# A change to a kernel

A Trainium2 kernel in raw Bass. Each change is traced through the code before it is run; then its result is given, and at the end why.

## The inputs

From the reference program:

~~~python
D_MODEL = 1024
BATCH = 1
SEQ = 512
DEPTH = 2
N_EVEN = (DEPTH + 1) // 2
N_ODD = DEPTH // 2
Q_BLOCK = 128
RMS_EPS = 1e-6
NEG_INF = -1e30
FOX_HEADS = 8
FOX_HEAD_DIM = 64
FOX_WIDTH = FOX_HEADS * FOX_HEAD_DIM
FORGET_BIAS_MEAN = 3.0
MLA_HEADS = 8
MLA_NOPE_DIM = 64
MLA_ROPE_DIM = 32
MLA_V_DIM = 64
MLA_Q_RANK = 384
MLA_KV_RANK = 256
ROPE_THETA = 10000.0
EVEN_IN_WIDTH = 3 * FOX_WIDTH + FOX_HEADS + MLA_Q_RANK + MLA_KV_RANK + MLA_ROPE_DIM
EVEN_MIX_WIDTH = FOX_WIDTH + MLA_HEADS * MLA_V_DIM
DIFF_HEADS = 8
DIFF_HEAD_DIM = 64
DIFF_V_DIM = 2 * DIFF_HEAD_DIM
ODD_IN_WIDTH = 4 * DIFF_HEADS * DIFF_HEAD_DIM + DIFF_HEADS * DIFF_V_DIM
ODD_MIX_WIDTH = DIFF_HEADS * DIFF_V_DIM
D_FF = 2816
CONV_WIDTH = 3
DEPTH_2 = 1
N_MIXERS = 2
DN_HEAD_DIM = 128
DN_HEADS = D_MODEL // DN_HEAD_DIM
DN_WIDTH = DN_HEADS * DN_HEAD_DIM
DN_CONV = 4
DN_CHUNK = 64
DN_IN = 4 * DN_WIDTH + 2 * DN_HEADS
SWA_HEAD_DIM = 64
SWA_HEADS = D_MODEL // SWA_HEAD_DIM
WINDOW = 128
def setup_inputs(seed=0):
    out = dict(first_inputs(seed))
    for name, value in second_inputs(seed + 1).items():
        if name != "x":
            out[name + "_2"] = value
    return out
def setup_inputs(seed=0):
    import zlib
    import numpy as np
    out = dict(_drawn_inputs(seed))
    spreads = {}
    factors = {'odd_lambda_k1': 2.72,
     'ffn_conv_b': 3.096,
     'norm_mix_2': 6.371,
     'norm_mlp_2': 18.443,
     'norm_final_2': 8.071,
     'dn_norm_w_2': 23.086}
    for name, (base, spread) in spreads.items():
        noise = np.random.default_rng([zlib.crc32(name.encode()), seed]).standard_normal(out[name].shape)
        drawn = base * np.exp(spread * noise) if base else spread * noise
        out[name] = jnp.asarray(drawn.astype(out[name].dtype))
    for name, factor in factors.items():
        out[name] = (out[name] * factor).astype(out[name].dtype)
    return out
~~~

## The kernel

This version passes the check below. Parts that the changes do not touch are left out, as marked.

~~~python
from contextlib import ExitStack
import numpy as np
import concourse.bass as bass
import concourse.mybir as mybir
F32 = mybir.dt.float32
F32R = mybir.dt.float32r
LOG_EXP = "natural_log_exp_and_others"
ACT = mybir.ActivationFunctionType
ALU = mybir.AluOpType
AX = mybir.AxisListType
P = 128
SEQ, DM = 512, 1024
KT = DM // P
TT = SEQ // P
H = 8
# ... lines 16 to 72 left out
    def tick(self, name, event=None, by=1):
        s = self.sem(name)
        self.count[name] += by
        if event is not None:
            assert self.open is not None or self.again or event not in self.found, event
            self.found.setdefault(event, (name, self.count[name], 0))
            if self.open is not None:
                self.open.append((event, self.count[name]))
        return s, by
    def at(self, event, i=None):
        if self.known is None:
            return self.sem("first_build"), 1
        name, value, stride = self.known[event]
        if i is None:
            return self.sem(name), value
        return self.sem(name), i * stride + value
# ... lines 89 to 99 left out
        before, self.open = dict(self.count), []
# ... lines 101 to 110 left out
def build(nc, dram, known):
    ctx = ExitStack()
    with ctx:
        ev = Events(nc, ctx, known)
        tick, at = ev.tick, ev.at
        sem = ev.sem
        place = [((nc.sbuf_base + 63) // 64) * 64]
        def sb(name, shape, dt=F32, where=None):
            size = 4 * int(np.prod(shape[1:]))
            if where is None:
                where = place[0]
                place[0] += size
            assert where + size <= nc.sbuf_usable_end, (name, where + size - nc.sbuf_usable_end)
            return nc.alloc_sbuf_tensor_at(name, shape, dt, offset=where)
# ... lines 125 to 127 left out
        hL = sb("hL", [P, KT, SEQ], F32R)
        raw = [sb(f"raw{s}", [P, SLOT]) for s in range(2)]
        wH = [sb(f"wH{s}", [P, SLOT], F32R) for s in range(2)]
        wL = [sb(f"wL{s}", [P, SLOT], F32R) for s in range(2)]
        y_at = place[0]
        y = sb("y", [P, KT, SEQ])
        const = sb("const", [P, 768])
        vec = sb("vec", [P, NVEC])
        sq_at = place[0]
        sq = sb("sq", [P, 2, SEQ])
        ss = sb("ss", [P, SEQ])
        dg = sb("dg", [P, TT, P])
        small = sb("small", [P, 64])
        stat = sb("stat", [P, 64])
        base = place[0]
        ident, ones, window = const[:, 0:P], const[:, P:2 * P], const[:, 2 * P:]
        eps = small[:, 60:61]
        rinv = dg[:].rearrange("p t n -> p (t n)")
        wide_sums = ("ffn_pre0", "ffn_pre1", "mix2", "mlp2")
        def stage(items):
            place[0] = base
            return [sb(*it) for it in items]
        xin, = stage([("xin", [P, TT, DM])])
        xout = sb("xout", [P, TT, DM], F32, base + 4 * 2 * MLP_GROUP * SEQ)
# ... lines 152 to 155 left out
        cqRaw = sb("cqRaw", [P, 5, SEQ], F32, cq_at)
        foxH, foxL = sb("foxH", [P, 4, SEQ], F32R, qF_at), sb("foxL", [P, 4, SEQ], F32R, qF_at + 4 * 4 * SEQ)
        gate_rows = sb("gate_rows", [P, SEQ], F32, qF_at + 4 * 16 * SEQ)
        rank_inverse = sb("rank_inverse", [P, 2, SEQ], F32, qF_at + 4 * 18 * SEQ)
        qM, kM = sb("qM", [P, H, SEQ], F32, h_at), sb("kM", [P, H, SEQ], F32, h_at + 4 * H * SEQ)
        mH, mL, ft = stage([("mH", [P, MLP_GROUP, SEQ], F32R), ("mL", [P, MLP_GROUP, SEQ], F32R), ("ft", [P, 8, SEQ])])
        vO, dist, probO, lamt, dH, dL, qk = stage([
            ("vO", [P, TT, DM]), ("dist", [P, SEQ]), ("probO", [P, 2, 2, 1280]), ("lamt", [P, 128]),
            ("dH", [P, H, SEQ], F32R), ("dL", [P, H, SEQ], F32R), ("qk", [P, 2, 2, SEQ])])
        qkv, S, dconst, tok, lt, dec, attnBlk, kTok = stage([
            ("qkv", [P, 24, SEQ]), ("S", [P, H, P]), ("dconst", [P, 784]), ("tok", [P, 24, 32]),
            ("lt", [P, SEQ]), ("dec", [P, SEQ]), ("attnBlk", [P, 2, 8, P]), ("kTok", [P, 2, 8, P])])
# ... lines 168 to 174 stand in the diff
        wbaH, wbaL = sb("wbaH", [P, P], F32R, kTok_at + 4 * (P + SEQ)), sb("wbaL", [P, P], F32R, kTok_at + 4 * (2 * P + SEQ))
        oH, oL = sb("oH", [P, KT, SEQ], F32R, base), sb("oL", [P, KT, SEQ], F32R, base + 4 * 16 * SEQ)
        wide_at = {"ffn0_up0": (10752, 18944), "ffn1_up0": (10752, 18944), "odd_in": (59456, 20480), "dn_qkv": (59456, 20480)}
        wide = {name: [sb(f"{name}_second{f}", [P, SLOT], F32R, base + at_) for f, at_ in enumerate(ats)] for name, ats in wide_at.items()}
        late_half = {name: [sb(f"{name}_late{f}", [P, SLOT // 2], F32R, base + at_) for f, at_ in enumerate((67648, 28672))]
                     for name in ("odd_in", "dn_qkv")}
        xT = ss
# ... lines 182 to 188 stand in the diff
        gates_raw, gates_abs, gates_log = (tok[:, m:m + 2, :].rearrange("p a b -> p (a b)").rearrange("p (k n) -> p k n", k=8)
                                       for m in (12, 14, 16))
        coef, q_floor, o_sums, o_inv = tok[:, 19, 0:8], tok[:, 20, :], tok[:, 21, :], tok[:, 22, :]
        PT = y[:].rearrange("p (a j) n -> p a j n", a=2)
        bank = [ctx.enter_context(nc.psum_tensor(f"bank{b}", [P, 512], F32)) for b in range(8)]
# ... lines 194 to 228 left out
        def part(a):
            return slice(64 * a, 64 * a + 64)
        def token_half(f):
            return slice(256 * f, 256 * f + 256)
        def chunk(n):
            return slice(64 * n, 64 * n + 64)
        def blocks(ap):
            return ap.rearrange("p (n i) -> p n i", n=8)
        def over_free(cols):
            return cols.unsqueeze(2).to_broadcast([P, 8, 64])
        def over_chunks(m):
            return m.unsqueeze(1).to_broadcast([P, 8, 64])
# ... lines 241 to 319 left out
        def _(sp):
            def load(name, n, j, s):
                w = WIDTH[name]
                sp.dma_start(raw[s][:, 0:w].unsqueeze(1),
                             dram[name].rearrange("u p c -> p u c")[:, bass.ds(j, 1), :]).then_inc(w_in[s], 16)
# ... lines 325 to 331 left out
            def features(k):
                sp.dma_start(x[:, k, :], dram["x"][:, k, :]).then_inc(*tick(f"loaded_x{k}", f"in.x{k}", 16))
            sp.dma_start(vec[:, 0:8], dram["vec"][:, 0:8]).then_inc(*tick("loaded_gain", "in.gain", 16))
# ... lines 335 to 343 left out
            sp.dma_start(raw[1][:, 0:SLOT // 2], dram["even_in"][1, :, 0:SLOT // 2]).then_inc(*tick("second_loaded", "in.second", 16))
            sp.dma_start(raw[1][:, SLOT // 2:], dram["even_in"][1, :, SLOT // 2:]).then_inc(w_in[1], 16)
            sp.dma_start(const[:], dram["const"]).then_inc(*tick("loaded_const", "in.const", 16))
            sp.dma_start(vec[:, 8:], dram["vec"][:, 8:]).then_inc(*tick("loaded_vec", "in.vec", 16))
# ... lines 348 to 371 left out
            for t in range(3):
                for half in range(2):
                    sp.wait_ge(*at(f"out.copied{t}.{half}"))
                sp.dma_start(dram["out"][t * P:(t + 1) * P, :], xout[:, t, :]).then_inc(*tick(f"stored{t}", f"out.stored{t}", 16))
# ... lines 376 to 378 left out
        def _(pe):
            mm = nc.tensor.matmul
# ... lines 381 to 500 left out
            def token_sums(tag, event, i=None):
                pe.wait_ge(*at(event, i))
                if tag in wide_sums:
                    mm(bank[6][:], ones, ss[:], start=True, stop=True).then_inc(*tick("sums_pe", f"{tag}.sum{KT - 1}"))
# ... lines 505 to 597 left out
            def pair_scores(m):
# ... lines 599 to 615 left out
                for e in range(2):
                    if g < 4:
                        q, k = qF[half(e), g, i * P:n], kF[half(e), g, 0:n]
                    else:
                        rows = slice(0, (96, P)[e])
# ... lines 621 to 623 left out
                    mm(bank[2 + e][:, 0:n], q, k, start=True, stop=True).then_inc(*tick("pair_pe", f"pair.scores{m}.{e}"))
# ... lines 625 to 645 left out
            def rank_sum(what, squares):
# ... lines 647 to 649 left out
                mm(bank[7][:], ones, squares, start=True, stop=True).then_inc(*tick("sums_pe", f"{what}.sums"))
# ... lines 651 to 845 left out
            for t, (u, tl, k) in enumerate(begin):
                diff_events(12 * 16 + t)
                if k == 0:
# ... lines 849 to 852 left out
                    else:
                        pe.wait_ge(*at(f"diff.biased{H - 1}.0.1"))
# ... lines 855 to 860 left out
            def squares_summed(what, p, out):
                pe.wait_ge(*at(f"dn.{what}sq{p}"))
                for n in range(8):
                    for e in range(2):
                        o = P * (n % 4) + 64 * e
                        last = mm(out[part(e), n:n + 1], sq[:, n // 4, o:o + 64], ones[:, 0:1], start=True, stop=True)
                last.then_inc(*tick("dn_scalar_pe", f"dn.{what}sum{p}"))
# ... lines 868 to 870 left out
            def third(tl, k):
# ... lines 872 to 875 left out
                if (tl, k) == (0, 7):
                    pe.wait_ge(*at("dn.wba"))
                    for kk in range(KT):
                        c = slice(kk * 16, kk * 16 + 16)
                        last = three(bank[7][0:16, :], (wbaH[:, c], wbaL[:, c]), (hH[:, kk, :], hL[:, kk, :]), kk == 0, kk == KT - 1)
                    last.then_inc(*tick("dn_gate_pe", "dn.ba_rows"))
                if (tl, k) == (1, 5):
                    pe.wait_ge(*at("dn.ba_scaled"))
                    for n in range(8):
                        for e in range(2):
                            last = mm(bank[6][part(e), 8 * n:8 * n + 8], rows16[0:16, chunk(n)], pick16[:, 8 * e:8 * e + 8],
                                      start=True, stop=True)
                    last.then_inc(*tick("dn_gate_pe", "dn.ba"))
                    squares_summed("k", 0, bank[7][:, 0:8])
# ... lines 890 to 904 left out
            def gates(t):
                if t == 4:
                    pe.wait_ge(*at("dn.gates"))
                    mm(bank[6][:, 64:96], prefix, tok[:, 17, :], start=True, stop=True)
                    mm(bank[6][:, 96:128], chunk_mask, tok[:, 17, :], start=True, stop=True)
                    for e in range(2):
# ... lines 911 to 923 stand in the diff
                        last = mm(bank[b][part(e), chunk(n)], key(p, e, n), (key, query)[kind](p, e, n), start=True, stop=True)
                last.then_inc(*tick("dn_prep_pe", event))
            def small(b, left, right, event):
                for n in range(8):
                    for e in range(2):
                        last = mm(bank[b][part(e), chunk(n)], left[part(e), chunk(n)], right[part(e), chunk(n)], start=True, stop=True)
                last.then_inc(*tick("dn_prep_pe", event))
            def to_tokens(p, f, kind, event):
                for n in range(4):
                    last = nc.tensor.transpose(bank[4][:, n * P:(n + 1) * P], (value if kind else keys)(p, 4 * f + n), ident)
                last.then_inc(*tick("dn_prep_pe", event))
            def prep(p, t):
                if t == 0:
                    if p == 0:
                        pe.wait_ge(evac, t0 + 6)
# ... lines 939 to 952 stand in the diff
                    pe.wait_ge(*at(f"dn.din{p}"))
                    pe.wait_ge(*at(f"dn.silu{6 * p + 3}"))
                    grams(p, 2, 1, f"dn.qk{p}")
                for rnd in range(1, 6):
                    if t == 4 + 4 * rnd:
                        pe.wait_ge(*at(f"dn.x{p}.{rnd - 1}"))
                        if rnd == 1:
                            squares_summed("q", p, bank[4][:, 0:8])
                            pe.wait_ge(*at(f"dn.attn{p}"))
                        small(2, lt, xT, f"dn.lx{p}.{rnd}")
                    if t == 6 + 4 * rnd:
                        pe.wait_ge(*at(f"dn.t{p}.{rnd}"))
                        small(3, dec, yT, f"dn.xx{p}.{rnd}")
# ... lines 966 to 971 left out
                if t == 18:
                    pe.wait_ge(*at(f"dn.kt{p}.1"))
                    pe.wait_ge(*at(f"dn.silu{6 * p + 5}"))
# ... lines 975 to 978 left out
            def scan_read(p, n):
                for e in range(2):
# ... lines 981 to 983 left out
                    mm(bank[5 + e][:, P * e:P * e + P], key_query(p, e, n), S[:, 2 * p + e, :], start=True, stop=True)\
                        .then_inc(*tick("scan_pe", f"scan.ws{p}.{n}.{e}"))
            def scan_solve(p, n):
# ... lines 987 to 991 left out
                mm(bank[5][:, 2 * P:3 * P], yBlk[:, p % 2, n, :], R, start=True, stop=True).then_inc(*tick("scan_pe", f"scan.v{p}.{n}"))
            def scan_write(p, n):
# ... lines 994 to 1001 left out
                mm(bank[6][:, 0:P], attnBlk[:, p % 2, n, :], vNew[:], start=True, stop=True).then_inc(*tick("scan_pe", f"scan.at{p}.{n}"))
# ... lines 1003 to 1096 left out
        def _(act):
            def a(out, in_, func, **kw):
                return nc.scalar.activation(out, in_, func, **kw)
# ... lines 1100 to 1125 left out
            def inverse_root(dst, src, n, log, event):
                a(dst, src, ACT.Ln, bias=eps, scale=1.0 / n).then_inc(*tick("norm_act", log))
# ... lines 1128 to 1314 left out
            act.wait_ge(*at("in.eps"))
# ... lines 1316 to 1319 left out
            act.dma_start(rope[:], dram["rope"]).then_inc(*tick("loaded_rope", "in.rope", 16))
            def gate_bias(g):
# ... lines 1322 to 1325 left out
                act.dma_start(cB[:, g % 2, :, :], dram["gate_rows"][2 * g:2 * g + 2, :].unsqueeze(0).to_broadcast([P, 2, SEQ]))\
                    .then_inc(*tick(f"gate_loaded{g}", f"gate.bias{g}", 16))
            act.wait_ge(*at("gate.min"))
            gate_log = prob[0:H, 0, 0:512]
            a(gate_log, misc[0:H, :], ACT.Abs, bias=v("b_forget")[0:H, :]).then_inc(*tick("gate_act", "gate.abs"))
# ... lines 1331 to 1333 left out
            a(gate_log, gate_log, ACT.Ln, bias=1.0).then_inc(*tick("gate_act", "gate.ln"))
            act.wait_ge(*at("gate.rows"))
            act.dma_start(dram["gate_rows"], gate_rows[0:H, :]).then_inc(*tick("gate_stored", "gate.stored", 16))
# ... lines 1337 to 1362 left out
            for t in range(34, 240):
# ... lines 1364 to 1370 left out
                if 146 <= t < 162 and t % 2 == 0:
# ... lines 1372 to 1374 left out
                    if l == 0:
                        act.wait_ge(*at("rope.key"))
                        for e in range(2):
                            rows = slice(64 * (1 - e), 64 * (1 - e) + 32)
# ... lines 1379 to 1406 left out
                if t == 188:
                    act.wait_ge(*at("rope.sin1"))
                    a(small[:, 8:9], eps, ACT.Copy).then_inc(evac, TILES["even_ukv"] + TILES["even_uq"])
# ... lines 1410 to 1445 left out
            act.dma_start(dist[:], dram["dist"]).then_inc(*tick("loaded_dist", "in.dist", 16))
# ... lines 1447 to 1465 left out
            def diff_root(p):
                act.wait_ge(*at(f"diff.mean{2 * p + 1}"))
                a(small[:, 16:24], small[:, 8:16], ACT.Ln, bias=eps, scale=1.0 / P).then_inc(*tick("diff_act", f"diff.log{p}"))
# ... lines 1469 to 1499 left out
            act.dma_start(wba[:], dram["wba"]).then_inc(*tick("loaded_wba", "in.wba", 16))
            act.dma_start(dconst[:], dram["dconst"]).then_inc(*tick("loaded_dconst", "in.dconst", 16))
# ... lines 1502 to 1505 left out
            a(identD[:], ident, ACT.Copy)
            a(maskD[:], dconst[:, 256:320], ACT.Copy).then_inc(*tick("dn_gate_act", "dn.masks"))
            def tap3(l):
                evacuated("dn_qkv", l)
                if l >= 2:
                    act.wait_ge(*at(f"dn.silu{l - 2}"))
                a(y[:, l % 2, :], y[:, 2 + l % 2, :], ACT.Copy, scale=conv_col(3, l)).then_inc(*tick("dn_conv_act", f"dn.tap3.{l}"))
            def silu(l):
                act.wait_ge(*at(f"dn.tap0.{l}"))
                a(home(l), blocks(y[:, l % 2, :]), ACT.Silu).then_inc(*tick("dn_conv_act", f"dn.silu{l}"))
# ... lines 1516 to 1518 left out
            def squares_of(what, p, kind, *clear):
                act.wait_ge(*at(f"dn.silu{6 * p + 2 * kind + 1}"))
                for event in clear:
                    act.wait_ge(*at(event))
                a(sq[:].rearrange("p a (n e i) -> p (a n) e i", n=4, e=2), quarters(p)[:, :, 1:3] if kind == 0 else quarters(p)[:, :, 0:4:3],
# ... lines 1524 to 1530 stand in the diff
                for e in range(2):
                    last = a(key_size[part(1 - e), 8 * p:8 * p + 8], lnss[part(e), p, :], ACT.Exp, scale=0.5)
                last.then_inc(*tick("dn_scalar_act", f"dn.size{p}"))
                a(expo[:, p, 1, :], expo[:, p, 1, :], ACT.Exp).then_inc(*tick("dn_scalar_act", f"dn.expo{p}"))
# ... lines 1535 to 1540 stand in the diff
                act.wait_ge(*at("dn.expabs"))
                a(gates_abs, gates_abs, ACT.Ln, bias=1.0).then_inc(*tick("dn_gate_act", "dn.ln"))
            def gates(t):
                if t == 5:
                    act.wait_ge(*at("dn.base"))
                    for e in range(2):
                        last = a(gl[:, e::2, :], bank[6][:, 256 + 32 * e:288 + 32 * e].rearrange("p (q n) -> p q n", q=4), ACT.Exp)
                    last.then_inc(*tick("dn_gate_act", "dn.totals"))
                    a(tok[:, 2, :], tok[:, 1, :], ACT.Exp).then_inc(*tick("dn_gate_act", "dn.egc"))
# ... lines 1550 to 1556 stand in the diff
                else:
                    act.wait_ge(*at(f"dn.din{p - 1}"))
                for e in range(2):
# ... lines 1560 to 1568 stand in the diff
                        act.wait_ge(*at(f"dn.k{p}.{f}"))
                        a(kTok[:, p % 2, 4 * f:4 * f + 4, :], bank[4][:].rearrange("p (n d) -> p n d", n=4), ACT.Copy)\
                            .then_inc(*tick("dn_prep_act", f"dn.kt{p}.{f}"))
            def scan(p, n):
                if n == 0:
                    act.wait_ge(*at(f"dn.expo{p}"))
                act.wait_ge(*at(f"scan.v{p}.{n}"))
                for e in range(2):
                    last = a(vBlk[part(e), e, :], bank[5][part(e), 2 * P:3 * P], ACT.Copy, scale=expo[part(e), p, 1, n:n + 1])
                last.then_inc(*tick("scan_act", f"scan.vd{p}.{n}"))
                a(vNew[:], bank[5][:, 2 * P:3 * P], ACT.Copy).then_inc(*tick("scan_act", f"scan.vn{p}.{n}"))
            def scan_read(p, n):
                act.wait_ge(*at(f"scan.ws{p}.{n}.1"))
                for e in range(2):
                    rows = part(e)
                    a(output(p, n)[rows, :], bank[5 + e][rows, P * e:P * e + P], ACT.Copy, scale=tok[rows, 2, 8 * p + n:8 * p + n + 1])\
# ... lines 1585 to 1591 stand in the diff
                a(o_half(oH, p, f), z_half(p, f), ACT.Copy).then_inc(*tick("dn_back_act", f"dn.hi{p}.{f}"))
            hi_early("dn_qkv", 3)
            for l in (0, 1):
                tap3(l)
            for l in (0, 1):
                silu(l)
            squares_of("k", 0, 0)
            for l in (2, 3):
                tap3(l)
            silu(2)
            softplus()
            key_norm(0)
            tap3(4)
            silu(3)
            for t in range(208 + len(out_begin)):
                for p, n in scans_at(t, 0):
                    scan_read(p, n)
# ... lines 1609 to 1615 stand in the diff
                        gate_rows_in(p)
                for p in range(4):
                    prep(p, t - prep_slot(p))
                for l in range(4, 24):
                    if t == conv_slot(l) + 1 and l > 4:
                        tap3(l)
                    if t == conv_slot(l) + (8 if l > 4 else 14):
                        silu(l)
                for l in range(8):
# ... lines 1625 to 1635 stand in the diff
                for cols, _, slot, (p, f) in roots:
                    if t == slot:
                        act.wait_ge(*at(f"dn.var{p}.{f}"))
                        nc.scalar.preload_act_table_set(LOG_EXP)
                        a(o_inv[:, cols], o_inv[:, cols], ACT.Ln, scale=1.0 / P).then_inc(*tick("dn_scalar_act", f"dn.log{p}.{f}"))
# ... lines 1641 to 1708 left out
            act.dma_start(dram["out"][3 * P:4 * P, :], xout[:, 3, :]).then_inc(*tick("stored3", "out.stored3", 16))
        @block.vector
        def _(dve):
            tt, ts, stt = nc.vector.tensor_tensor, nc.vector.tensor_scalar, nc.vector.scalar_tensor_tensor
            def chain(ins, name, event, i=None):
                ins.then_inc(*tick(name, event))
                dve.wait_ge(*at(event, i))
# ... lines 1716 to 1768 left out
            def half_summed(name, f):
# ... lines 1770 to 1772 left out
                tt(ss[:, cols], ss[:, cols], sq[:, 0, cols], ALU.add).then_inc(*tick("tail_sums_dve", f"{name}.ss6.{f}"))
            def post_pre(prev, down, post, tag, name):
# ... lines 1775 to 1779 left out
                def added(k, cols, event):
                    dve.wait_ge(*at(f"{post}.t{event}"))
                    tt(x[:, k, cols], x[:, k, cols], y[:, k, cols], ALU.add).then_inc(*tick("norm_dve", f"{post}.x{event}"))
# ... lines 1783 to 1837 left out
            def tile_out(name, i, a_, mode, t0=0):
# ... lines 1839 to 1841 left out
                if mode != "y":
                    done(name, i * 4 + a_)
                    dst = (x if mode[0] == "x" else y)[:, bass.ds(i * 4 + (a_ + t0), 1), :]
                    tt(dst, dst, bank[a_][:].unsqueeze(1), ALU.add).then_inc(evac, 1)
# ... lines 1846 to 1849 left out
                tt(ss[:], ss[:], sq[:, a_ % 2, :], ALU.add).then_inc(*tick("sums_dve", f"{tag}.ss"))
# ... lines 1851 to 1855 left out
            def normed_out(name, down, following):
# ... lines 1857 to 1862 left out
                for l in range(6):
                    if down:
                        lo_of(l + 1, cols=WIDTH[name])
                        done(name, l)
                        tt(y[:, l, :], y[:, l, :], bank[l % 4][:], ALU.add).then_inc(evac, 1)
# ... lines 1868 to 1871 left out
                    if l:
# ... lines 1873 to 1875 left out
                        tt(ss[:], sq[:, 0, :] if l == 1 else ss[:], sq[:, l % 2, :], ALU.add).then_inc(*tick("sums_dve", f"{name}.ss{l}"))
# ... lines 1877 to 1904 left out
            nc.vector.memset(eps, EPS).then_inc(*tick("norm_dve", "in.eps"))
# ... lines 1906 to 1989 left out
            def rotated(g):
                dve.wait_ge(*at(f"rope.sin{g}"))
                tt(sq[:, g, :], sq[:, g, :], ss[:], ALU.add).then_inc(*tick("rope_dve", f"rope.rotated{g}"))
# ... lines 1993 to 2002 left out
            ts(gate_rows[0:H, :], gate_log, -1.0, None, ALU.mult).then_inc(*tick("gate_dve", "gate.rows"))
            for t in range(34, 240):
# ... lines 2005 to 2013 left out
                if t == 57:
# ... lines 2015 to 2017 left out
                    tt(misc[64:96, :], misc[64:96, :], sq[64:96, 1, :], ALU.add).then_inc(*tick("rope_dve", "rope.key"))
                if t in (91, 100):
                    k = 1 if t == 91 else 2
                    dve.wait_ge(*at(f"cq.sq{k}"))
                    tt(sq[:, 0, :], sq[:, 0, :], sq[:, 1, :], ALU.add).then_inc(*tick("norm_dve", "cq.added" if k == 1 else "cq.squares"))
                if t == 115:
                    dve.wait_ge(*at("cq.sq4"))
                    tt(ss[:], ss[:], sq[:, 1, :], ALU.add).then_inc(*tick("norm_dve", "ckv.squares"))
# ... lines 2026 to 2090 left out
            ts(lamt[:, 68:69], lamt[:, 68:69], -LAMBDA_INIT, None, ALU.add).then_inc(*tick("lam_dve", "lam.minus"))
            ts(lamt[:, 70:71], v("subln"), 1.0 - LAMBDA_INIT, None, ALU.mult).then_inc(*tick("lam_dve", "lam.gain"))
            dve.wait_ge(*at("mix_pre1.tokens"))
            def odd_evict(l):
# ... lines 2095 to 2097 left out
                if u % 3 == 2:
                    c = 256 * (u // 3)
                    tt(vO[:, 2 * tl:2 * tl + 2, c:c + 256], b[:].rearrange("p (t n) -> p t n", t=2),
                       stat[:, 56 + 2 * tl:58 + 2 * tl].unsqueeze(2).to_broadcast([P, 2, 256]), ALU.mult).then_inc(evac, 1)
# ... lines 2102 to 2186 left out
            tt(wbaL[:], wba[:], wbaH[:].bitcast(F32), ALU.subtract).then_inc(*tick("dn_gate_dve", "dn.wba"))
# ... lines 2188 to 2193 left out
            def taps(ls):
                for tap in (2, 1, 0):
                    for l in ls:
                        d = 3 - tap
                        dve.wait_ge(*at(f"dn.tap{tap + 1}.{l}"))
                        stt(y[:, l % 2, d:], y[:, 2 + l % 2, 0:SEQ - d], conv_col(tap, l), y[:, l % 2, d:],
                            ALU.mult, ALU.add).then_inc(*tick("dn_conv_dve", f"dn.tap{tap}.{l}"))
            def evicted_z(l):
                done("dn_z", l)
                if l in (4, 5):
                    dve.wait_ge(*at(f"dn.silu{18 + l}"))
                tt(z_tile(l), bank[l % 2][:], rinv, ALU.mult).then_inc(evac, 1)
            def tap(l, n):
                d = 3 - n
                dve.wait_ge(*at(f"dn.tap{n + 1}.{l}"))
                stt(y[:, l % 2, d:], y[:, 2 + l % 2, 0:SEQ - d], conv_col(n, l), y[:, l % 2, d:],
                    ALU.mult, ALU.add).then_inc(*tick("dn_conv_dve", f"dn.tap{n}.{l}"))
            def gate_inputs():
                dve.wait_ge(*at("dn.ba"))
                by8 = bank[6][:, 0:64].rearrange("p (n k) -> p k n", k=8)
                tt(gates_raw, by8, v("dt_bias", 0, 8).unsqueeze(2).to_broadcast([P, 8, 8]), ALU.add)\
                    .then_inc(*tick("dn_gate_dve", "dn.z"))
            def gate_logs():
                dve.wait_ge(*at("dn.z"))
                dve.wait_ge(*at("dn.ln"))
                chain(stt(gates_raw, gates_raw, 0.0, gates_abs, ALU.max, ALU.add), "dn_gate_dve", "dn.softplus")
                stt(gates_log, gates_raw, -1.0, coef.unsqueeze(2).to_broadcast([P, 8, 8]), ALU.mult, ALU.mult)\
                    .then_inc(*tick("dn_gate_dve", "dn.gates"))
            def gates(t):
                if t == 4:
                    dve.wait_ge(*at("dn.gates"))
                    dve.wait_ge(*at("dn.gc"))
                    chain(nc.vector.tensor_copy(tok[:, 1, :], bank[6][:, 64:96]), "dn_gate_dve", "dn.gc_copied")
                    quad = [tok[:, m, :].rearrange("p (q n) -> p q n", q=4) for m in (16, 1)]
                    chain(tt(base_k[:, :, 0, :], quad[1], quad[0], ALU.subtract), "dn_gate_dve", "dn.begun")
                    tt(base_k[:, :, 1, :], bank[6][:, 96:128].rearrange("p (q n) -> p q n", q=4), base_k[:, :, 0, :], ALU.subtract)\
                        .then_inc(*tick("dn_gate_dve", "dn.base"))
                    key_base(0)
                if t == 6:
                    dve.wait_ge(*at("dn.egc"))
# ... lines 2234 to 2242 stand in the diff
                tt(shift[:, p, :], lnss[:, p, :], base_k[:, p, 0, :], ALU.add).then_inc(*tick("dn_scalar_dve", f"dn.shift{p}"))
# ... lines 2244 to 2258 stand in the diff
                if t == 4:
                    dve.wait_ge(*at(f"dn.qk{p}"))
                    for e in range(2):
                        last = tt(attnBlk[part(e), p % 2, :, part(e)], blocks(bank[2][part(e), :]), blocks(dec[part(e), :]), ALU.mult)
                    last.then_inc(*tick("dn_prep_dve", f"dn.attn{p}"))
                if t == 8:
                    dve.wait_ge(*at(f"dn.qsum{p}"))
                    ts(q_floor[:, 8 * p:8 * p + 8], bank[4][:, 0:8], EPS, EPS * P * P, ALU.add, ALU.mult)\
                        .then_inc(*tick("dn_prep_dve", f"dn.qs{p}"))
                for rnd in range(1, 6):
                    if t == 4 + 4 * rnd:
                        dve.wait_ge(*at(f"dn.lx{p}.{rnd}"))
                        tt(blocks(dec[:]), blocks(bank[2][:]), over_chunks(merges[rnd - 1]), ALU.mult)\
                            .then_inc(*tick("dn_prep_dve", f"dn.t{p}.{rnd}"))
                    if t == 6 + 4 * rnd:
                        dve.wait_ge(*at(f"dn.xx{p}.{rnd}"))
                        dve.wait_ge(*at(f"dn.y{p}.{rnd - 1}"))
                        if rnd < 5:
                            chain(tt(yp, yp, bank[3][:], ALU.subtract), "dn_prep_dve", f"dn.y{p}.{rnd}")
                            nc.vector.transpose(xT[:], yp).then_inc(*tick("dn_prep_dve", f"dn.x{p}.{rnd}"))
                        else:
                            for e in range(2):
                                last = tt(yBlk[part(1 - e), p % 2, :, part(e)], blocks(yp[part(e), :]), blocks(bank[3][part(e), :]), ALU.subtract)
                            last.then_inc(*tick("dn_prep_dve", f"dn.y{p}.{rnd}"))
                for f in range(2):
                    if t == 19 + 4 * f:
                        dve.wait_ge(*at(f"dn.v{p}.{f}"))
                        dve.wait_ge(*at(f"dn.size{p}"))
                        b4 = key_size[:, 8 * p + 4 * f:8 * p + 4 * f + 4].unsqueeze(2).to_broadcast([P, 4, P])
                        tt(four_values(p, f), bank[4][:].rearrange("p (n d) -> p n d", n=4), b4,
                           ALU.mult).then_inc(*tick("dn_prep_dve", f"dn.bv{p}.{f}"))
            def scan_right(p, n):
# ... lines 2291 to 2293 left out
                for e in range(2):
                    dve.wait_ge(*at(f"scan.ws{p}.{n}.{e}"))
                    rows = part(1 - e)
                    last = stt(R[rows, :], bank[5 + e][rows, P * e:P * e + P], minus_egc[rows, p, n:n + 1], value(p, n)[rows, :], ALU.mult, ALU.add)
                last.then_inc(*tick("scan_dve", f"scan.r{p}.{n}"))
            def scan_state(p, n):
# ... lines 2300 to 2309 left out
                tt(output(p, n), output(p, n), bank[6][:, 0:P], ALU.add).then_inc(*tick("scan_dve", f"scan.o{p}.{n}"))
            def o_summed(p, f):
                dve.wait_ge(*at(f"dn.osq{p}.{f}"))
                o = 8 * p + 4 * f
                nc.vector.tensor_reduce(o_sums[:, o:o + 4], sq[:, f, :].rearrange("p (n d) -> p n d", n=4), AX.X, ALU.add)\
                    .then_inc(*tick("dn_scalar_dve", f"dn.os{p}.{f}"))
# ... lines 2316 to 2340 left out
            tt(rows16[:], bank[7][0:16, :], rinv[0:16, :], ALU.mult).then_inc(*tick("dn_gate_dve", "dn.ba_scaled"))
# ... lines 2342 to 2349 left out
            for t in range(208 + len(out_begin)):
# ... lines 2351 to 2358 left out
                    if t == conv_slot(l) and l > 4:
                        evicted(l)
                    if t - conv_slot(l) in ((2, 4, 6) if l > 4 else (10, 11, 12)):
                        tap(l, {2: 2, 4: 1, 6: 0, 10: 2, 11: 1, 12: 0}[t - conv_slot(l)])
                for l in range(8):
# ... lines 2364 to 2370 stand in the diff
                for cols, slot, _, (p, f) in roots:
                    if t == slot:
                        for q in range(cols.start // 8, (cols.stop + 7) // 8):
                            dve.wait_ge(*at(f"dn.qs{q}"))
                        dve.wait_ge(*at(f"dn.os{p}.{f}"))
                        tt(o_inv[:, cols], o_sums[:, cols], q_floor[:, cols], ALU.add).then_inc(*tick("dn_scalar_dve", f"dn.var{p}.{f}"))
# ... lines 2377 to 2434 left out
            for l in range(4, 6):
                lo_early("mlp_down2", l - 3)
                done("mlp_down2", l - 4)
                tt(x[:, l, :], x[:, l, :], bank[l - 4][:], ALU.add).then_inc(evac, 1)
                dve.wait_ge(*at(f"mlp_down2.sq{l}"))
                dve.wait_ge(*at("mlp_down1.tile3.ss" if l == 4 else "mlp_down2.ss4"))
                tt(ss[:], ss[:], sq[:, l % 2, :], ALU.add).then_inc(*tick("sums_dve", f"mlp_down2.ss{l}"))
# ... lines 2442 to 2455 left out
        def _(pool):
            def masked(m):
# ... lines 2458 to 2460 left out
                else:
                    pool.wait_ge(*at(f"gate.bias{g}"))
# ... lines 2463 to 2490 left out
def constants():
# ... lines 2492 to 2496 left out
    chunk = (i // 64) == (j // 64)
# ... lines 2498 to 2515 left out
def kernel(**inputs):
# ... lines 2517 to 2581 left out
    def program(known):
        nc = bacc.Bacc("TRN2", target_bir_lowering=False, num_devices=1, dynamic_dma_scratch_size=8192)
        dram = {n: nc.dram_tensor(f"in_{n}", t.shape, F32, kind="ExternalInput").ap() for n, t in arrays.items()}
        dram["gate_rows"] = nc.dram_tensor("gate_rows", (H, SEQ), F32, kind="Internal").ap()
        dram["gc_rows"] = nc.dram_tensor("gc_rows", (32, P), F32, kind="Internal").ap()
        dram["out"] = nc.dram_tensor("out", (SEQ, DM), F32, kind="ExternalOutput").ap()
# ... lines 2588 to 2592 left out
~~~

## The check

Each version is built for the chip and then run in the instruction-level simulator with its race detector on. The run must end, and the outputs must be finite and agree with the reference within bounds. A version can fail by a data race, a semaphore race, a deadlock, NaN or inf, wrong values, a read of memory that it has not written, or a refusal by the build. The simulator fills memory that was never written with NaN and refuses most reads of bytes that still belong to an earlier tile.

## Change 1, to the kernel above

~~~diff
--- before.py
+++ after.py
@@ -168,7 +168,7 @@
         vNew, vBlk = sb("vNew", [P, P]), sb("vBlk", [P, 2, P])
         yBlk = sb("yBlk", [P, 2, 8, P], F32, y_at + 4 * 4 * SEQ)
         yT, R = window, vec[:, VEC["conv0"]:VEC["conv0"] + P]
-        rowsG, gl, gcB = sb("rowsG", [64, P]), sb("gl", [P, H, 8]), sb("gcB", [P, SEQ])
+        rowsG, gl, gcB = sb("rowsG", [32, P]), sb("gl", [P, H, 8]), sb("gcB", [P, SEQ])
         identD, maskD = sb("identD", [P, P], F32R), sb("maskD", [P, 64], F32R)
         kTok_at = base + 4 * (24 * SEQ + H * P + 784 + 24 * 32 + 6 * SEQ)
         wba, rows16 = sb("wba", [P, P], F32, kTok_at), sb("rows16", [16, SEQ], F32, kTok_at + 4 * P)
@@ -182,7 +182,7 @@
         prefix, chunk_mask, firsts, eye, pick16 = (dconst[:, 0:P], dconst[:, P:2 * P], dconst[:, 320:384], dconst[:, 704:768],
                                                    dconst[0:16, 768:784])
         merges = [dconst[:, 384 + 64 * m:448 + 64 * m] for m in range(5)]
-        key_size, gc_egc, tot = tok[:, 0, :], tok[:, 1:3, :].rearrange("p a b -> p (a b)"), tok[:, 3, :]
+        key_size, tot = tok[:, 0, :], tok[:, 3, :]
         base_k, expo = (tok[:, 4 + 3 * m:7 + 3 * m, :].rearrange("p a b -> p (a b)").rearrange("p (q k n) -> p q k n", q=4, k=3)
                         for m in range(2))
         shift, minus_egc, lnss = (tok[:, m, :].rearrange("p (q n) -> p q n", q=4) for m in (10, 11, 18))
@@ -911,13 +911,15 @@
                         last = mm(bank[6][:, 256 + 32 * e:288 + 32 * e], chunk_mask[:, 64 * e:64 * e + 1].to_broadcast([P, P]),
                                   tok[:, 17, :], start=True, stop=True)
                     last.then_inc(*tick("dn_gate_pe", "dn.gc"))
-                if t == 10:
-                    pe.wait_ge(*at("dn.egc"))
-                    nc.tensor.transpose(bank[6][0:64, P:2 * P], gc_egc, ident).then_inc(*tick("dn_gate_pe", "dn.rows_turned"))
+                if t == 7:
+                    pe.wait_ge(*at("dn.gc_copied"))
+                    pe.wait_ge(*at("dn.lnss0"))
+                    nc.tensor.transpose(bank[7][0:32, 0:P], tok[:, 1, :], ident).then_inc(*tick("dn_gate_pe", "dn.rows_turned"))
             def key_scalars(p, t):
-                if p and t == 36:
+                if p and t == 38:
                     pe.wait_ge(*at(f"dn.bv{p - 1}.1"))
-                    squares_summed("k", p, bank[4][:, 0:8])
+                    pe.wait_ge(*at(f"dn.silu{6 * p + 1}"))
+                    grams(p, 4, 0, f"dn.kk{p}")
             def grams(p, b, kind, event):
                 for n in range(8):
                     for e in range(2):
@@ -939,14 +941,13 @@
                         pe.wait_ge(*at("dn.rows"))
                         for n in range(8):
                             for e in range(2):
-                                mm(bank[2][part(e), chunk(n)], ident[0:64, n:n + 1].to_broadcast([64, 64]), rowsG[0:64, part(e)],
+                                mm(bank[2][part(e), chunk(n)], ident[0:32, n:n + 1].to_broadcast([32, 64]), rowsG[:, part(e)],
                                    start=n == 0, stop=False, skip_group_check=True)
                         last = mm(blocks(bank[2][:]), identD[:], over_chunks(maskD[:]), start=False, stop=True, skip_group_check=True)
                         last.then_inc(*tick("dn_prep_pe", "dn.spread0"))
+                        grams(p, 3, 0, f"dn.kk{p}")
                     else:
                         pe.wait_ge(*at(f"dn.y{p - 1}.5"))
-                    grams(p, 3, 0, f"dn.kk{p}")
-                    if p:
                         pe.wait_ge(*at(f"dn.silu{6 * p + 3}"))
                         grams(p, 2, 1, f"dn.qk{p}")
                 if t == 4 and p == 0:
@@ -1524,7 +1525,7 @@
                   ACT.Square).then_inc(*tick("dn_sq_act", f"dn.{what}sq{p}"))
             def key_norm(p):
                 act.wait_ge(*at(f"dn.ksum{p}"))
-                a(lnss[:, p, :], bank[4][:, 0:8] if p else bank[7][:, 0:8], ACT.Ln, bias=eps)\
+                a(lnss[:, p, :], lnss[:, p, :] if p else bank[7][:, 0:8], ACT.Ln, bias=eps)\
                     .then_inc(*tick("dn_scalar_act", f"dn.lnss{p}"))
             def key_exponents(p):
                 act.wait_ge(*at(f"dn.exponents{p}"))
@@ -1535,6 +1536,7 @@
             def softplus():
                 act.wait_ge(*at("dn.z"))
                 a(gates_abs, gates_raw, ACT.Abs).then_inc(*tick("dn_gate_act", "dn.abs"))
+                nc.scalar.preload_act_table_set(LOG_EXP)
                 a(coef, v("a_log", 0, 8), ACT.Exp)
                 act.wait_ge(*at("dn.abs"))
                 a(gates_abs, gates_abs, ACT.Exp, scale=-1.0).then_inc(*tick("dn_gate_act", "dn.expabs"))
@@ -1550,7 +1552,7 @@
                     key_exponents(0)
             def gate_rows_out():
                 act.wait_ge(*at("dn.rows"))
-                act.dma_start(dram["gc_rows"], rowsG[0:32, :]).then_inc(*tick("dn_rows_stored", "dn.rows_stored", 16))
+                act.dma_start(dram["gc_rows"], rowsG[:]).then_inc(*tick("dn_rows_stored", "dn.rows_stored", 16))
             def gate_rows_in(p):
                 if p == 1:
                     act.wait_ge(*at("dn.rows_stored"))
@@ -1560,9 +1562,10 @@
                     act.dma_start(blocks(gcB[part(e), :]), dram["gc_rows"][8 * p:8 * p + 8, part(e)].unsqueeze(0).to_broadcast([64, 8, 64]))\
                         .then_inc(*tick(f"dn_rows_loaded{p}", f"dn.rows_in{p}" if e else None, 16))
             def prep(p, t):
-                if t == 1:
+                if t == (-5 if p else 1):
                     act.wait_ge(*at(f"dn.din{p}"))
                     a(dec[:], dec[:], ACT.Exp).then_inc(*tick("dn_prep_act", f"dn.dec{p}"))
+                if t == 1:
                     squares_of("q", p, 1, f"dn.ksum{p}", *([f"dn.os{p - 2}.1"] if p >= 2 else []))
                 for f in range(2):
                     if t == 11 + 4 * f:
@@ -1585,7 +1588,7 @@
                         .then_inc(*tick("scan_act", f"scan.read{p}.{n}.{e}"))
             def o_squared(p, f):
                 act.wait_ge(*at(f"scan.o{p}.{4 * f + 3}"))
-                act.wait_ge(*at(f"dn.os2.{f}" if p == 3 else f"dn.qsum{p + 1}" if f == 0 else f"dn.ksum{p + 2}" if p < 2 else "dn.qsum3"))
+                act.wait_ge(*at(f"dn.os2.{f}" if p == 3 else f"dn.qsum{p + 1}"))
                 a(sq[:, f, :].rearrange("p (n d) -> p n d", n=4), outputs(p, f), ACT.Square).then_inc(*tick("dn_sq_act", f"dn.osq{p}.{f}"))
             def head_hi(p, f):
                 act.wait_ge(*at(f"dn.gated{p}.{f}"))
@@ -1609,7 +1612,7 @@
                 for p, n in scans_at(t, 1):
                     scan(p, n)
                 gates(t)
-                if t == 13:
+                if t == 10:
                     gate_rows_out()
                 for p in range(1, 4):
                     if t == prep_slot(p - 1) + 8:
@@ -1625,11 +1628,10 @@
                     if t == 154 + 8 * l:
                         silu_z(l)
                 for p in range(1, 4):
-                    if t == 48 * p - 14:
-                        squares_of("k", p, 0, f"dn.qsum{p - 1}", *([f"dn.os{p - 2}.0"] if p >= 2 else []))
-                    if t == 48 * p - 11:
+                    if t == 48 * p - 8:
+                        nc.scalar.preload_act_table_set(LOG_EXP)
                         key_norm(p)
-                    if t == 48 * p - 9:
+                    if t == 48 * p - 6:
                         key_exponents(p)
                 for p, f in halves_at(t, squared_at):
                     o_squared(p, f)
@@ -2234,9 +2236,16 @@
                     for e in range(2):
                         last = ts(tok[part(1 - e), 11, :], tok[part(e), 2, :], -1.0, None, ALU.mult)
                     last.then_inc(*tick("dn_gate_dve", "dn.minus"))
-                if t == 7:
+                if t == 8:
                     dve.wait_ge(*at("dn.rows_turned"))
-                    nc.vector.tensor_copy(rowsG[:], bank[6][0:64, P:2 * P]).then_inc(*tick("dn_gate_dve", "dn.rows"))
+                    nc.vector.tensor_copy(rowsG[:], bank[7][0:32, 0:P]).then_inc(*tick("dn_gate_dve", "dn.rows"))
+            def key_sums(p):
+                dve.wait_ge(*at(f"dn.kk{p}"))
+                dve.wait_ge(*at(f"dn.qsum{p - 1}"))
+                if p >= 2:
+                    dve.wait_ge(*at(f"dn.os{p - 2}.0"))
+                chain(tt(blocks(sq[:, 0, :]), blocks(bank[4][:]), over_chunks(eye), ALU.mult), "dn_scalar_dve", f"dn.diag{p}")
+                nc.vector.tensor_reduce(lnss[:, p, :], blocks(sq[:, 0, :]), AX.X, ALU.add).then_inc(*tick("dn_scalar_dve", f"dn.ksum{p}"))
             def key_base(p):
                 dve.wait_ge(*at(f"dn.lnss{p}"))
                 dve.wait_ge(*at("dn.base"))
@@ -2244,15 +2253,15 @@
                 tt(expo[:, p, 1, :], base_k[:, p, 1, :], lnss[:, p, :], ALU.subtract).then_inc(*tick("dn_scalar_dve", f"dn.exponents{p}"))
             def prep(p, t):
                 yp = yT
-                if t == 0:
+                if t == (-6 if p else 0):
                     dve.wait_ge(*at(f"dn.masked{p}" if p else "dn.spread0"))
                     dve.wait_ge(*at(f"dn.shift{p}"))
                     tt(blocks(dec[:]), blocks(gcB[:] if p else bank[2][:]), over_free(shift[:, p, :]), ALU.subtract)\
                         .then_inc(*tick("dn_prep_dve", f"dn.din{p}"))
-                if t == 2:
+                if t == (1 if p else 2):
                     dve.wait_ge(*at(f"dn.kk{p}"))
                     dve.wait_ge(*at(f"dn.dec{p}"))
-                    chain(tt(lt[:], bank[3][:], dec[:], ALU.mult), "dn_prep_dve", f"dn.lt{p}")
+                    chain(tt(lt[:], bank[4 if p else 3][:], dec[:], ALU.mult), "dn_prep_dve", f"dn.lt{p}")
                     chain(tt(blocks(yp), blocks(lt[:]), over_chunks(firsts), ALU.mult), "dn_prep_dve", f"dn.first{p}")
                     chain(tt(blocks(yp), over_chunks(eye), blocks(yp), ALU.subtract), "dn_prep_dve", f"dn.y{p}.0")
                     nc.vector.transpose(xT[:], yp).then_inc(*tick("dn_prep_dve", f"dn.x{p}.0"))
@@ -2364,7 +2373,9 @@
                     if t == 152 + 8 * l:
                         evicted_z(l)
                 for p in range(1, 4):
-                    if t == 48 * p - 11:
+                    if t == 48 * p - 9:
+                        key_sums(p)
+                    if t == 48 * p - 7:
                         key_base(p)
                 for p, f in halves_at(t - 1, squared_at):
                     o_summed(p, f)
~~~

### Trace

1. The hunks in order.
 - `rowsG` goes from 64 to 32 partitions; its per-partition size stays 512 B.
 - The name `gc_egc` is dropped.
 - PE `gates`: the turn moves from t 10 to t 7, from bank 6 to bank 7, with 32 output rows; its waits become `dn.gc_copied` and `dn.lnss0`.
 - PE `key_scalars`: `squares_summed("k")` is replaced by `grams(p, 4, 0)` at t 38.
 - PE `prep`: the spread uses K=32; `kk` goes to bank 3 only for p=0.
 - ACT `key_norm`: for p>0 it works in place on `lnss`.
 - ACT table preloads are added in `softplus` and before `key_norm(p)`.
 - `gate_rows_out` moves from 13 to 10 and stores `rowsG[:]`.
 - ACT `prep`: the `dec` Exp moves to -5 for p>0.
 - `o_squared`: waits are simplified to `qsum{p+1}`.
 - ACT key slots become -8 and -6; the key squaring is gone.
 - DVE: the rows copy is at 8 from bank 7; there is a new `key_sums`; `din` is at -6; `lt` is at 1, from bank 4.
 - DVE key slots become -9 and -7.

2. `rowsG` and the spread. The copy `tensor_copy(rowsG[:], bank[7][0:32, 0:P])` fills all 32x128. The spread has lhsT `ident[0:32, n:n+1]` broadcast to [32,64] and rhs `rowsG[:, part(e)]` [32,64], giving 64 output rows at `part(e)`. For p=0, n=0..7 it selects rows 0..7, the gc rows of head pair 0. The old rows 32..63 held egc and met zeros in `ident` for n<8, so they added nothing. Is a 32-row by 64-column operand legal? `rows16[0:16, chunk(n)]` into `bank[6][part(e), ...]` is the same tile shape with K=16, and the Trainium skill's tensor-engine page allows row and column strips in multiples of 32 to compose. The row start is 0 for both halves, so different column tiles share the bank, which its PSUM page permits. The DRAM tensor `gc_rows` is (32, P), matching `rowsG[:]`. Closed.

3. The turn into bank 7. Input `tok[:, 1, :]` is [128,32], output [32,128], identity 128x128. The input is written by the copy ticking `dn.gc_copied`, on which PE waits. Bank 7 last held the p=0 key sums, read by ACT for `lnss0`; PE waits on that too. The earlier `dn.ba_rows` content was read into `rows16` before `dn.ba_scaled`, on which PE waits before the sums. `dn.lnss0` is issued by `key_norm(0)` ahead of the ACT loop, so no cycle arises. A later writer of bank 7 (the scan, in lines left out) follows PE's own wait on `dn.rows` in `prep(0)`.

4. The lost wait on `dn.egc`. Did it protect bank 6 columns 256:320, read by ACT for `gl`, before `scan_read` overwrites bank 6? DVE still waits `at("dn.egc")` at gates t 6. DVE then produces `dn.rows` at t 8, and PE waits on `dn.rows`. The egc activation follows the `gl` reads on ACT's strict FIFO. DVE's own reads of bank 6 (`gc_copied`, `base`) precede `dn.rows` too. PE is still behind every reader. Closed by the wait on `dn.rows`.

5. Slot order for p=0. PE turns at 7, DVE copies at 8, ACT stores at 10 with a wait on `dn.rows`. PE's t 7 needs DVE's t 4 copy only. No cycle.

6. Bank 4 as home of `kk{p}`. PE waits `dn.bv{p-1}.1`, DVE's last read of bank 4. The ACT reads `dn.kt{p-1}.f` precede it, since PE waited `kt{p-1}.1` at t 18 before the value transposes. It also waits `dn.silu{6p+1}`, the same event that guarded the old key squares. DVE reads the bank twice: in `key_sums` and at prep t 1 in `lt`. The next printed PE write of bank 4 is `squares_summed("q", p, bank[4][:, 0:8])` at t 8, after `dn.x{p}.0`. That event comes after `lt` on DVE, behind chained waits. The key transposes' call lines are left out, but their evacuations at 11 and 15 follow that slot. Scan uses 5, 6 and 7; z uses `bank[l % 2]`. Nothing shown intrudes.

7. Is the diagonal the same quantity? `grams(p, b, 0)` writes `key.T @ key` per chunk n at `part(e)`, so diagonal entry i is the squared norm of token i. `eye` is `dconst[:, 704:768]`, [128,64], already used as the identity in both halves by `over_chunks(eye)` minus `yp`. Reduce over X of [P,8,64] gives [P,8], the shape of `lnss[:, p, :]`. The (part(e), n) layout is that of `squares_summed`. The multiply has one PSUM input, which is legal for VectorE, and the chain waits on `dn.diag{p}` before the reduce, as the Trainium skill's vector page demands. ACT then waits `ksum{p}` and takes Ln in place. `key_base` waits `lnss{p}`. Closed.

8. `sq` hazards. `key_sums(p)` writes `sq[:, 0, :]`. Earlier accesses: the q squares of p-1 (both halves), read by PE, covered by `qsum{p-1}`; the o squares of p-2 half 0, read under `os{p-2}.0`, awaited. Trip p=1: `qsum0` only. p=2: `qsum1`, `os0.0`. p=3: `qsum2`, `os1.0`. Could DVE wait on its own later `os`? In the old code DVE's `key_base` at 48p-11 waited `lnss{p}`, which needed ACT squares behind `os{p-2}.0`; so that event already preceded 48p-11 on DVE, hence precedes 48p-9.

9. Does the weaker `o_squared(p, 1)` wait leave a hole? It writes `sq[:, 1, :]`; `key_sums` touches only half 0, so `ksum{p+2}` is no longer needed. The q squares of p+1 were read at `qsum{p+1}`, still awaited. The next q squares, p+2, wait `ksum{p+2}` and `os{p}.1`. Half 0 of `o_squared(p, 0)` waits `qsum{p+1}`, and `key_sums(p+2)` waits its `os`. Closed.

10. `dec` written early. DVE's `din{p}` at -6 overwrites `dec` read by PE in `small(3, dec, yT)` of round 5, p-1. DVE waited `dn.xx{p-1}.5` at t 26 of the earlier prep. `prep_slot` is left out; the constants -9, -8, -7, then -6, -5 fit 48p for p>0. For p=0 the old t 36 wait on `bv0.1` needs PE's late transposes by then, so its slot is about 14 or less and t 26 falls by about 40, before 42. `din` needs `shift{p}` from 48p-7, one slot earlier. `masked{p}` hangs on `gate_rows_in(p)` at prep_slot(p-1)+8, earlier still.

11. `lt` at t 1 needs `dec{p}` from ACT at -5. PE at t 0 writes `qk` in bank 2 after `dn.y{p-1}.5`, by which DVE had read bank 2 for round 5. `attn` at t 4 follows DVE's `dec{p}` wait. Closed.

12. The preloads name a set holding both exp and ln, so the Ln and Exp right behind each need no table switch between them. Semaphores keep one incrementing engine each: `dn_scalar_dve`, `dn_prep_pe`, `dn_gate_pe`.

13. Weighing: no fault was met. The riskiest new access is the DVE write and read of `sq[:, 0, :]` in `key_sums`, closed by `dve.wait_ge(*at(f"dn.qsum{p - 1}"))` with `os{p-2}.0` before it and `ksum{p}` after it. What remains open is the unprinted `prep_slot` and call order. The forecast is a pass.

Verdict before the run: it passes the check (chance of passing: 84 in 100).

### Result

The version passed the check. It also gave the right result on a Trainium2 chip.

## Why change 1 passed

A near version failed with a data race:

~~~text
PsumBankConflict: PSUM bank conflict (core 0): DVE READ(bank6) and the earlier PE WRITE(bank6) both use PSUM bank 6, partitions 0-31, and nothing orders them: the earlier instruction is PE instruction #6162 and engine DVE is only synchronized with PE instructions through #6152.
Prior Instruction I-6657 :  PE Matmult wait:S[dn_gate_dve]>=6 out=[dt.float32@bank6_set+128:[[512, 32], [1, 128]]] in=[dt.float32@const_59_set:[[768, 128], [1, 128]], dt.float32@tok_98_set+32:[[768, 128], [1, 32]]] start_tensor_calc=True stop_tensor_calc=True is_transpose=True tile_size=(128, 32) tile_position=(0, 0)  update:S[dn_gate_pe]++1
[cut]
~~~

From that version to this one:

~~~diff
--- before.py
+++ after.py
@@ -914,5 +914,6 @@
                 if t == 7:
                     pe.wait_ge(*at("dn.gc_copied"))
-                    nc.tensor.transpose(bank[6][0:32, P:2 * P], tok[:, 1, :], ident).then_inc(*tick("dn_gate_pe", "dn.rows_turned"))
+                    pe.wait_ge(*at("dn.lnss0"))
+                    nc.tensor.transpose(bank[7][0:32, 0:P], tok[:, 1, :], ident).then_inc(*tick("dn_gate_pe", "dn.rows_turned"))
             def key_scalars(p, t):
                 if p and t == 38:
@@ -2238,5 +2239,5 @@
                 if t == 8:
                     dve.wait_ge(*at("dn.rows_turned"))
-                    nc.vector.tensor_copy(rowsG[:], bank[6][0:32, P:2 * P]).then_inc(*tick("dn_gate_dve", "dn.rows"))
+                    nc.vector.tensor_copy(rowsG[:], bank[7][0:32, 0:P]).then_inc(*tick("dn_gate_dve", "dn.rows"))
             def key_sums(p):
                 dve.wait_ge(*at(f"dn.kk{p}"))
~~~

The easiest break was the moved gate transpose. In the near version it wrote `bank[6][0:32, P:2 * P]` behind `pe.wait_ge(*at("dn.gc_copied"))` alone. That event follows only the copy of `bank[6][:, 64:96]`. DVE next computes `dn.begun`, then reads `bank[6][:, 96:128]` for `dn.base`. The message names a DVE read and a PE write of bank 6 on partitions 0-31; the read is likely this one. Disjoint columns do not help: the Trainium skill's PSUM page says two engines in one bank and quadrant collide, and the message agrees.

Before the change, the t 10 transpose waited on `dn.egc`. ACT ticks that after its own wait on `dn.base`, so the DVE read was over.

This version writes `bank[7][0:32, 0:P]` instead, which leaves the `dn.base` read alone in bank 6. Bank 7 still held the pair 0 key sums that ACT reads in `key_norm(0)`. `pe.wait_ge(*at("dn.lnss0"))` orders that read before the write. The printed lines do not show that `dn.gc_copied` covers that read: `dn.gates` depends on `dn.ln`, which ACT issues before `key_norm(0)`. Bank 7 without this wait: not run.

The trace in hindsight. The forecast was right. Step 3 decided it: it traced bank 7's earlier readers and closed them with `dn.lnss0` and `dn.ba_scaled`. Step 4 put the DVE `base` read ahead of `dn.rows` for later writers, without asking what the transpose would have met in bank 6.

Step 5 is false: "PE's t 7 needs DVE's t 4 copy only". The code also waits there on `dn.lnss0`, an ACT event; there is still no cycle, since `key_norm(0)` precedes the ACT loop.

Step 3's scan writer of bank 7 and step 10's slot of "about 14 or less" rested on left-out lines. The pass settles those doubts for this run.

To carry over. When a PSUM write moves earlier and its wait is swapped for an earlier event, list every other-engine access to that bank and quadrant up to the old event, other columns included. Check that the new waits cover each, or that the new bank's own readers are covered.
